# A change to a kernel

A Trainium2 kernel in raw Bass. Each change is traced through the code before it is run; then its result is given, and at the end why.

## The inputs

From the reference program:

~~~python
D_MODEL = 1024
BATCH = 1
SEQ = 256
DEPTH = 2
N_A_LAYERS = DEPTH // 2
N_B_LAYERS = DEPTH - N_A_LAYERS
POOL_WINDOWS = (2, 4, 8, 16)
N_POOL_GROUPS = len(POOL_WINDOWS)
POOL_GROUP = D_MODEL // N_POOL_GROUPS
HEAD_DIM = 64
N_HEADS = D_MODEL // HEAD_DIM
MOBA_BLOCK = 256
MOBA_TOPK = 3
Q_BLOCK = 128
NUM_BUCKETS = 32
MAX_DISTANCE = 128
D_FF = -(-8 * D_MODEL // (3 * 256)) * 256
EPS = 1e-6
N_MIXERS = 4
N_HEADS_GROUP = D_MODEL // (N_MIXERS * HEAD_DIM)
GROUP_WIDTH = N_HEADS_GROUP * HEAD_DIM
MIX_WIDTH = N_MIXERS * GROUP_WIDTH
Q_BLK = 128
GRID_W = 64
NA_ROWS = 8
NA_COLS = 16
DIFF_QK_DIM = HEAD_DIM // 2
DIL_PATTERNS = ((128, 1), (512, 4), (2048, 16))
MLA_Q_RANK = D_MODEL // 4
MLA_KV_RANK = D_MODEL // 8
MLA_NOPE = HEAD_DIM
MLA_ROPE = HEAD_DIM // 2
MLA_V = HEAD_DIM
ROPE_THETA = 10000.0
T5_BUCKETS = 32
T5_MAX_DIST = 1024
T5_HEADS = 2 * N_HEADS_GROUP
D_FF_2 = ((8 * D_MODEL + 3 * 256 - 1) // (3 * 256)) * 256
_drawn_inputs = setup_inputs
def setup_inputs(seed=0):
    out = dict(first_inputs(seed))
    for name, value in second_inputs(seed + 1).items():
        if name != "x":
            out[name + "_2"] = value
    return out
def setup_inputs(seed=0):
    import zlib
    import numpy as np
    out = dict(_drawn_inputs(seed))
    spreads = {}
    factors = {'kv_norm': 2.668, 'na_rpb_2': 4.45, 'mla_q_norm_2': 8.0, 'mla_kv_norm_2': 6.864}
    for name, (base, spread) in spreads.items():
        noise = np.random.default_rng([zlib.crc32(name.encode()), seed]).standard_normal(out[name].shape)
        drawn = base * np.exp(spread * noise) if base else spread * noise
        out[name] = __import__('jax').numpy.asarray(drawn.astype(out[name].dtype))
    for name, factor in factors.items():
        out[name] = (out[name] * factor).astype(out[name].dtype)
    return out
~~~

## The kernel

This version passes the check below. Parts that the changes do not touch are left out, as marked.

~~~python
import math
from contextlib import ExitStack
import numpy as np
import concourse.bass as bass
from concourse import mybir
F32 = mybir.dt.float32
F32R = mybir.dt.float32r
ALU = mybir.AluOpType
ACT = mybir.ActivationFunctionType
AX_X = mybir.AxisListType.X
P = 128
T = 256
D = 1024
TT = T // P
KC = D // P
# ... lines 16 to 25 left out
IDLE_MATMULS = (10, 5, 6, 5)
HD = 64
NBUCKET = 32
SEQ_D = 2 * T
MLA_QR, MLA_KVR, ROPE = 256, 128, 32
# ... lines 31 to 34 left out
BAND_W = P + 32
T5_ROW = 64
POOL_U = 0
FFN_U = [1, 50, 99, 148]
# ... lines 39 to 57 left out
def shape_constants():
# ... lines 59 to 86 left out
    first = np.clip(c - 8, 0, 48)[:, None]
    inside = (c[None, :] >= first) & (c[None, :] < first + 16)
    out["c_nmask"] = np.tile(np.where(inside, 0, NEG).astype(f)[:, ::-1], (2, 1))
    half = ROPE // 2
# ... lines 91 to 142 left out
def bass_two_stacks(nc, a, c, out):
    ctx = ExitStack()
    with ctx:
        def sb(name, shape, dt=F32):
            return ctx.enter_context(nc.sbuf_tensor(name, shape, dt))
        def sem(name):
            return ctx.enter_context(nc.semaphore(name))
# ... lines 150 to 152 left out
        x = sb("x", [P, TT, D])
        xn = sb("xn", [P, TT, D])
        gains = sb("gains", [P, 2, D])
        h_both = sb("h_both", [P, KC, 2, T], F32R)
        h_hi, h_lo = h_both[:, :, 0, :], h_both[:, :, 1, :]
# ... lines 158 to 162 left out
        vg = sb("vg", [P, 2, TT, 4 * HD])
# ... lines 164 to 168 left out
        ssq = sb("ssq", [P, TT, 2])
        usq = sb("usq", [P, TT])
# ... lines 171 to 179 left out
        msm = sb("msm", [P, TT, 2])
        tables = sb("tables", [T5_ROW + NBUCKET + 1, 24])
        gcol = sb("gcol", [P, KC])
        nmask = sb("nmask", [P, 64])
        rope = sb("rope", [P, T])
        rope_tok = sb("rope_tok", [P, TT, 2 * ROPE])
        krt = sb("krt", [P, TT, 2, ROPE])
# ... lines 187 to 194 left out
        band = band_flat[:, 0:4 * BAND_W]
        band_s = [band_flat[:, 4 * BAND_W:8 * BAND_W], band_flat[:, 8 * BAND_W:8 * BAND_W + 4 * P]]
# ... lines 197 to 199 left out
        pool_y = pr[:, 0:4, :, :].rearrange("p i a b -> p i (a b)")
# ... lines 201 to 213 left out
            return xn[:, 0, t * LAT_W:(t + 1) * LAT_W]
        latT_hi, latT_lo = o_hi[:, 0:3, :], o_hi[:, 3:6, :]
        ropet = pt[:, 2:4, :]
        dno = xn[:, 0, 0:HALF]
        dfm = xn[:, 1, 0:HALF]
        dsquare = xn[:, 0, HALF:D]
        x_gained = pr[:, 0:4, :, :].rearrange("p (t i) a b -> p t (i a b)", t=TT)
        bias_moba = bias[:, 0:16 * T].rearrange("p (h k) -> p h k", h=16)
        bias_diff = bias[:, 0:4 * 384].rearrange("p (h k) -> p h k", h=4)
        bias_dil = bias[:, 1536:3072].rearrange("p (h k) -> p h k", h=4)
        bias_na = bias[:, 3072:5120].rearrange("p (q h k) -> p q h k", q=2, h=4)
# ... lines 225 to 236 stand in the diff
        layer_in = [sem("layer_in0"), sem("layer_in1")]
        gains_in = [sem("gains_in0"), sem("gains_in1")]
        band_in = sem("band_in")
        scratch_out, bias_in, bias2_in, na_in = sem("scratch_out"), sem("bias_in"), sem("bias2_in"), sem("na_in")
        na_ready = sem("na_ready")
        diff_low, diff_in = sem("diff_low"), [sem("diff_in%d" % k) for k in range(4)]
        near_low, near_in = sem("near_low"), sem("near_in")
        consts_set, pad_set, vec_done, vec_out = sem("consts_set"), sem("pad_set"), sem("vec_done"), sem("vec_out")
        x_ready, squares, msq_ready, rstd_ready = sem("x_ready"), sem("squares"), sem("msq_ready"), sem("rstd_ready")
        xn_ready, xT_ready, hT_hi, hT_lo = sem("xn_ready"), sem("xT_ready"), sem("hT_hi"), sem("hT_lo")
        acc_ready = sem("acc_ready")
        scaled_ready = sem("scaled_ready")
        gate_sum, up_sum = sem("gate_sum"), sem("up_sum")
        silu_ready, glu_ready, act_hi, act_ready = sem("silu_ready"), sem("glu_ready"), sem("act_hi"), sem("act_ready")
        act_tile0 = sem("act_tile0")
        gate_up_tile0, act_transposed = sem("gate_up_tile0"), sem("act_transposed")
        proj_out, pair_tile0 = sem("proj_out"), sem("pair_tile0")
        key_half, keys_out = sem("key_half"), sem("keys_out")
        scores, maxed, exped, summed, normed = sem("scores"), sem("maxed"), sem("exped"), sem("summed"), sem("normed")
        transposed, pt_ready, pv_done = sem("transposed"), sem("pt_ready"), sem("pv_done")
        out_hi, out_lo = sem("out_hi"), sem("out_lo")
        mla_sq, mla_ms, mla_rs, mla_lat, mla_t, mla_tT, mla_tL = (sem("mla_sq"), sem("mla_ms"), sem("mla_rs"),
                                                          sem("mla_lat"), sem("mla_t"), sem("mla_tT"), sem("mla_tL"))
        latent_tile0 = sem("latent_tile0")
        mla_g, mla_rope, mla_qk, mla_copied = sem("mla_g"), sem("mla_rope"), sem("mla_qk"), sem("mla_copied")
        d_sq, d_red, d_ms, d_rs, d_n = sem("d_sq"), sem("d_red"), sem("d_ms"), sem("d_rs"), sem("d_n")
        d_copied, d_turned, d_back, d_hi = sem("d_copied"), sem("d_turned"), sem("d_back"), sem("d_hi")
        lam_r, lam_x, lam_done, vchain = sem("lam_r"), sem("lam_x"), sem("lam_done"), sem("vchain")
        pool_d, rpb_in, ones_set, zeros_set, warmed = sem("pool_d"), sem("rpb_in"), sem("ones_set"), sem("zeros_set"), sem("warmed")
        fin, stored = sem("fin"), sem("stored")
# ... lines 267 to 273 left out
        LAST_U = {1: POOL_U, 2: FFN_U[0] + 32, 3: MOBA_U + 15, 4: FFN_U[1] + 32, 6: MIX_U[0] + 15,
                  7: FFN_U[2] + 32, 8: MIX_U[1] + 15, 9: FFN_U[3] + 32}
# ... lines 276 to 289 left out
        for l in range(2):
            i0, q0, _ = stage_items(l)
            nt = 0
            for ev in mix_script():
                if ev[0] == "T":
                    first = item_of_head(ev[1])
                    for i in range(first, first + (2 if 8 <= ev[1] < 12 else 1)):
# ... lines 297 to 323 left out
        def k8(w, c0, width=FB):
# ... lines 325 to 353 left out
        def _(sp):
            def load(src, n, b=0, slot=None):
                if not (isinstance(n, int) and n < SLOTS and isinstance(b, int)):
                    sp.wait_ge(lo_ready, n - 2 + 3 * b)
# ... lines 358 to 361 left out
            def load_gain(j):
                if j >= 2:
# ... lines 364 to 366 left out
                    else:
                        sp.wait_ge(xn_ready, 4 * XN_NO[prev] + 4)
# ... lines 369 to 430 left out
            def load_layer(l):
                n = MIX_U[l] + UP_U
                sp.wait_ge(lo_ready, n - 2)
                wuq, wuk, wuv = up_weights(raw, l)
                u = a["w_uq_2"][l].rearrange("(k p) (h n) -> p k h n", p=P, h=4)
                for k in range(2):
                    for lo, hi, at in ((0, MLA_D, 0), (80, 96, 96), (64, 80, 112)):
                        sp.dma_start(wuq[:, k, :, at:at + hi - lo], u[:, k, :, lo:hi]).then_inc(layer_in[l], 16)
# ... lines 439 to 489 left out
        def _(pool):
# ... lines 491 to 497 left out
            def rsqrt(version):
                for t in range(TT):
# ... lines 500 to 512 left out
            def load_diff(n, items, done):
                to, order = (o_lo, (diff_hi, diff_hi, diff_lo, diff_lo)) if n == 5 else (o_hi, (diff_hi, diff_lo, diff_hi, diff_lo))
                for i in items:
                    c_, r = (i - 8) // 4, (i - 8) % 4
                    for b, part in enumerate(order):
                        pool.dma_start(to[32 * b:32 * b + 32, DIFF_SLOT[i - 8], :],
                                       part[n][32 * r:32 * r + 32, c_, :]).then_inc(done, 16)
# ... lines 520 to 540 left out
            for t in range(TT):
# ... lines 542 to 551 left out
        def _(act):
            def split(n, b=0):
                s = slot_of(n)
                act.wait_ge(raw_in[s], 16 * (n // SLOTS + 1 + b))
                if not (isinstance(b, int) and n + 3 * b < SLOTS):
                    act.wait_ge(units_used, n - 2 + 3 * b)
                w = width_of(n) if isinstance(n, int) else UNIT
                act.activation(whi[:, s, 0:w], raw[:, s, 0:w], ACT.Copy).then_inc(hi_ready, 1)
            def square(version, t, h, count=1):
# ... lines 561 to 566 left out
                    act.wait_ge(squares, part_no(version, t, h))
                act.activation(junk[:, :], x[:, t, h * HALF:(h + 1) * HALF], ACT.Square, scale=1.0 / 32,
                               accum_out=ssq[:, t, h:h + 1]).then_inc(squares, count)
            def h_out(j, t, h):
                dst = o_hi if j == 3 else h_hi
                act.wait_ge(xT_ready, 4 * (HT_NO[j] - 1) + 2 * t + h + 1)
                act.activation(dst[:, 4 * h:4 * h + 4, t * P:(t + 1) * P],
                               bank[2 * t + h][:, :].rearrange("p (c k) -> p c k", c=4), ACT.Copy).then_inc(hT_hi, 1)
            def norm(j, square_too=True, late_split=None, by_tile=False):
                by_tile = by_tile or late_split is not None
                for t in range(TT):
                    for h in range(2):
# ... lines 579 to 584 stand in the diff
                            h_out(j, 0, h)
                for t in range(1 if by_tile else 0, TT):
                    for h in range(2):
                        h_out(j, t, h)
            def ffn(f):
                u0, e0, g0 = FFN_U[f], NB * f, (NB - 1) * f
                norm([1, 4, 7, 9][f], late_split=u0 + 1, by_tile=True)
                if f == 0:
                    act.wait_ge(vec_done, 1)
                    act.activation(vecs[0:24, :], bank[6][0:24, :], ACT.Copy).then_inc(vec_out, 1)
                split(u0 + 2)
                if f == 0:
# ... lines 597 to 599 left out
                def first_silu(t):
# ... lines 601 to 606 left out
                    i = act.activation(pr[:, 0, t, :], bank[ACC[t]][:, pair_cols(FFN_U[f])[0]], ACT.Silu)
                    if t:
                        i.then_inc(silu_ready, 1)
                def first_act_hi():
                    act.wait_ge(act_transposed, f + 1)
                    act.activation(o_hi[:, 0:2, :], bank[ACC[2]][:, :].rearrange("p (c k) -> p c k", c=2), ACT.Copy).then_inc(act_hi, 1)
# ... lines 613 to 638 left out
            def proj_copy(no, n, dst, bk, scale=1.0):
                act.wait_ge(units_used, n + 1)
                act.activation(dst, bk, ACT.Copy, scale=scale).then_inc(proj_out, 1)
            def exps(i, item, biased, width0=T):
                act.wait_ge(maxed, i + 1)
                s = i % 8
                for q in range(2):
                    w = width0 if q == 0 else T
                    src = pr[:, s, q, 0:w] if biased else bank[i % 2][:, q * T:q * T + w]
                    e = act.activation(pr[:, s, q, 0:w], src, ACT.Exp, bias=negmax[:, s, q:q + 1],
                                       scale=-1.0 if biased else 1.0, accum_out=psumrow[:, s, q:q + 1])
                e.then_inc(exped, 1)
            def pt_copy(q, head, width):
# ... lines 652 to 654 left out
                act.activation(pt[:, head % 4, 0:width], bank[2 + q % 2][:, 0:width], ACT.Copy).then_inc(pt_ready, 1)
            def o_copy(no, nheads, bk, chunk):
                act.wait_ge(pv_done, nheads)
                act.activation(o_hi[:, chunk:chunk + 2, :], bank[bk][:, :].rearrange("p (c k) -> p c k", c=2),
                               ACT.Copy).then_inc(out_hi, 1)
            act.wait_ge(zeros_set, 1)
            act.activation(junk[:, 0:T], o_lo[:, 0, :].bitcast(F32), ACT.Square).then_inc(warmed, 1)
            act.wait_ge(warmed, 1)
            act.dma_start(band, c["c_band"].rearrange("p g n -> p (g n)")).then_inc(band_in, 16)
            for t in range(TT):
                square(0, t, 0, 2)
            act.wait_ge(gain_turned, 1)
            act.activation(gcol[:, :], bank[7][:, 0:KC], ACT.Copy).then_inc(gcol_ready, 1)
            def pool_whi(part):
# ... lines 669 to 683 stand in the diff
                if k == "kv_h":
                    norm(2, late_split=MOBA_U + 1)
                elif k == "q_h":
                    norm(3, False)
                elif k == "split":
                    split(MOBA_U + ev[1])
                elif k == "proj" and ev[1] < 12:
                    n = ev[1]
                    bk = bank[6 if n == 2 else 4 + n % 2]
                    if n in MOBA_V:
                        if n == 10:
                            act.wait_ge(pv_done, 8)
                        act.wait_ge(pair_tile0, n // 10 + 1)
                        for t in range(TT):
                            if t:
                                act.wait_ge(units_used, MOBA_U + n + 1)
                            i = act.activation(vg[:, :, t, :], bank[4 + t if n == 1 else 5 - t][:, :].rearrange("p (a n) -> p a n", a=2), ACT.Copy)
                        i.then_inc(proj_out, 2)
                    elif n in MOBA_Q:
                        g = MOBA_Q.index(n)
                        proj_copy(n, MOBA_U + n, qall[:, 2 * g:2 * g + 2, :].rearrange("p a b -> p (a b)"), bk[:, :], HD ** -0.5)
# ... lines 705 to 712 left out
            def mix(l):
# ... lines 714 to 716 left out
                if l == 0:
                    done = [16]
                    def square_x(t, h):
# ... lines 720 to 723 left out
                        act.activation(junk[:, :], x[:, t, h * HALF:(h + 1) * HALF], ACT.Square, scale=1.0 / 32,
                                       accum_out=ssq[:, t, h:h + 1]).then_inc(squares, 1)
                        done[0] += 1
                    def square_gained(t):
# ... lines 728 to 730 left out
                        act.activation(xn[:, t, :], x_gained[:, t, :], ACT.Square, scale=1.0 / 32,
# ... lines 732 to 747 left out
                for ev in mix_script():
# ... lines 749 to 754 left out
                    elif k == "proj":
                        n = ev[1]
                        bk = bank[mix_bank(n)]
                        if n < 11:
# ... lines 759 to 765 left out
                            scale = 1.0
                            if kind == 1:
                                scale = (ROPE if g == 1 else HD) ** -0.5
# ... lines 769 to 785 left out
                    elif k == "mla_T":
                        act.wait_ge(small_in, 15 * 16)
                        act.wait_ge(mla_t, l + 1)
                        for cc in range(3):
                            e = act.activation(latT_hi[:, cc, :], bank[cc // 2][:, (cc % 2) * T:(cc % 2 + 1) * T], ACT.Copy,
                                               scale=mlag[:, l, cc:cc + 1])
                        e.then_inc(mla_tT, 1)
                    elif k == "residual":
                        if l == 0:
                            for t in range(TT):
                                act.wait_ge(rstd_ready, tile_no(5, t) + 1)
                                for h in range(2):
                                    cols = slice(h * HALF, (h + 1) * HALF)
                                    act.activation(x[:, t, cols], x_gained[:, t, cols], ACT.Copy, scale=rstd[:, t:t + 1]).then_inc(x_ready, 1)
                    elif k == "mla_G":
# ... lines 801 to 808 left out
                        act.activation(vg[:, 0].rearrange("p a b -> p (a b)"), bank[6][:, :], ACT.Copy).then_inc(mla_copied, 1)
# ... lines 810 to 814 left out
                    elif k == "diff_copy":
                        act.wait_ge(pv_done, hd0 + 12)
                        act.activation(dfm, bank[6][:, :], ACT.Copy).then_inc(d_copied, 1)
                    elif k == "diff_stats":
                        act.wait_ge(d_turned, l + 1)
                        act.activation(dsquare, bank[7][:, :], ACT.Square, scale=HD ** -0.5).then_inc(d_sq, 1)
                    elif k == "diff_T":
                        act.wait_ge(d_back, l + 1)
                        act.wait_ge(lam_done, 2)
                        act.activation(o_hi[:, 2:4, :], bank[1][:, :].rearrange("p (c k) -> p c k", c=2),
                                       ACT.Copy, scale=subln_s[:, l:l + 1]).then_inc(d_hi, 1)
# ... lines 826 to 836 left out
        def _(dve):
# ... lines 838 to 842 left out
            def split(n, b=0):
                s = slot_of(n)
                dve.wait_ge(hi_ready, n + 1 + 3 * b)
                w = width_of(n) if isinstance(n, int) else UNIT
                dve.tensor_tensor(wlo[:, s, 0:w], raw[:, s, 0:w], whi[:, s, 0:w].bitcast(F32), ALU.subtract).then_inc(lo_ready, 1)
            def add_residual(version, t, h):
                if (t, h) == (1, 1):
                    dve.wait_ge(units_used, LAST_U[version] + 1)
                else:
                    dve.wait_ge(acc_ready, 3 * ACC_NO[version] + 2 * t + h + 1)
# ... lines 853 to 857 left out
            def mean_square(version, t):
                dve.wait_ge(squares, part_no(version, t, 1) + 1)
                if version:
                    dve.wait_ge(rstd_ready, tile_no(version - 1, t) + 1)
                dve.tensor_scalar(msq[:, t:t + 1], ssq[:, t, 0:1], ssq[:, t, 1:2], EPS, ALU.add, ALU.add).then_inc(msq_ready, 1)
            def normalise(j, t, h):
                if (t, h) == (0, 0):
                    dve.wait_ge(gains_in[j % 2], 16 * (j // 2 + 1))
                dve.wait_ge(rstd_ready, tile_no(NORM_X[j], t) + 1)
                if j in XN_NO and XN_NO[j] > 1:
                    dve.wait_ge(xT_ready, 4 * (HT_NO[j] - 2) + 2 * t + 2)
                cols = slice(h * HALF, (h + 1) * HALF)
                dst = x if j == 5 else xn
                done = x_ready if j == 5 else fin if j == 10 else xn_ready
                dve.scalar_tensor_tensor(out=dst[:, t, cols], in0=x[:, t, cols], scalar=rstd[:, t:t + 1],
                                         in1=gains[:, j % 2, cols], op0=ALU.mult, op1=ALU.mult).then_inc(done, 1)
            def h_lo_out(j, t, h):
                dst, hi = (o_lo, o_hi) if j == 3 else (h_lo, h_hi)
                dve.wait_ge(hT_hi, 4 * HT_NO[j] + 2 * t + h + 1)
                cols = (slice(None), slice(4 * h, 4 * h + 4), slice(t * P, (t + 1) * P))
                dve.tensor_tensor(dst[cols], bank[2 * t + h][:, :].rearrange("p (c k) -> p c k", c=4),
                                  hi[cols].bitcast(F32), ALU.subtract).then_inc(hT_lo, 1)
            def split_part(n, part, of):
                s = slot_of(n)
                width = width_of(n) // of
                cols = slice(part * width, (part + 1) * width)
                if part == 0:
                    dve.wait_ge(hi_ready, n + 1)
                i = dve.tensor_tensor(wlo[:, s, cols], raw[:, s, cols], whi[:, s, cols].bitcast(F32), ALU.subtract)
                if part == of - 1:
                    i.then_inc(lo_ready, 1)
            def split_half(n, part):
                split_part(n, part, 2)
            def kv_norm():
# ... lines 892 to 894 left out
                mean_square(2, 0)
                normalise(2, 0, 0)
                normalise(2, 0, 1)
# ... lines 898 to 903 left out
                mean_square(2, 1)
                normalise(2, 1, 0)
                normalise(2, 1, 1)
# ... lines 907 to 909 left out
            def mixer_norm():
# ... lines 911 to 913 left out
                mean_square(7, 0)
                normalise(8, 0, 0)
                normalise(8, 0, 1)
# ... lines 917 to 921 left out
                mean_square(7, 1)
                normalise(8, 1, 0)
                normalise(8, 1, 1)
                split(MIX_U[1] + 1)
                h_lo_out(8, 1, 0)
                h_lo_out(8, 1, 1)
            def lambdas():
                dve.wait_ge(small_in, 15 * 16)
                for l in range(2):
                    for r in range(2):
                        dve.tensor_tensor_reduce(lam_in[:, l, 64 * r:64 * r + 32], lam_in[:, l, 64 * r:64 * r + 32],
                                                 lam_in[:, l, 64 * r + 32:64 * r + 64], 1.0, 0.0, ALU.mult, ALU.add,
                                                 lam_s[:, l, r:r + 1]).then_inc(lam_r, 1)
                for l in range(2):
                    init = 0.8 - 0.6 * math.exp(-0.3 * l)
                    dve.wait_ge(lam_x, l + 1)
# ... lines 938 to 943 stand in the diff
                def pool_scale(t, h):
                    no = 2 * t + h
# ... lines 946 to 955 stand in the diff
                    xs = x[:, t, h * HALF:(h + 1) * HALF]
                    dve.wait_ge(pool_out, no + 1)
                    dve.tensor_tensor(xs, xs, pool_y[:, no, :], ALU.add).then_inc(x_ready, 1)
                def first_norm():
                    pool_scale(0, 0)
# ... lines 961 to 971 stand in the diff
                    h_lo_out(1, 0, 1)
                    mean_square(1, 1)
                    split_part(u0, 0, 4)
                    normalise(1, 1, 0)
                    normalise(1, 1, 1)
                    for part in range(1, 4):
                        split_part(u0, part, 4)
                    h_lo_out(1, 1, 0)
                    h_lo_out(1, 1, 1)
                    split(u0 + 1)
                def later_norm():
                    add_residual(NORM_X[j], 0, 0)
                    add_residual(NORM_X[j], 0, 1)
                    mean_square(NORM_X[j], 0)
                    normalise(j, 0, 0)
                    normalise(j, 0, 1)
# ... lines 988 to 991 left out
                    mean_square(NORM_X[j], 1)
                    normalise(j, 1, 0)
                    normalise(j, 1, 1)
# ... lines 995 to 1004 left out
                def first_glu():
                    for t in range(TT):
                        if t == 0:
                            dve.wait_ge(silu_ready, e0 + 1)
                        i = dve.tensor_tensor(pr[:, 1, t, :], pr[:, 0, t, :], bank[ACC[t]][:, pair_cols(FFN_U[f])[1]], ALU.mult)
                    i.then_inc(glu_ready, 1)
                def first_act_lo():
                    dve.wait_ge(act_hi, e0 + 1)
                    dve.tensor_tensor(o_lo[:, 0:2, :], bank[ACC[2]][:, :].rearrange("p (c k) -> p c k", c=2),
                                      o_hi[:, 0:2, :].bitcast(F32), ALU.subtract).then_inc(act_ready, 1)
                def halves(bk):
                    return banks[:, bk:bk + 2, :].rearrange("p j (a t) -> p j t a", a=2)
# ... lines 1017 to 1024 left out
                def glu(b, par):
# ... lines 1026 to 1028 left out
                    dve.tensor_tensor(act32, sil, up32.rearrange("p a b -> p (a b)"), ALU.mult).then_inc(glu_ready, 1)
# ... lines 1030 to 1036 left out
                    dve.tensor_tensor(lo, act32, hi.bitcast(F32), ALU.subtract).then_inc(act_ready, 1)
                def last_glu():
# ... lines 1039 to 1044 left out
                    for t in range(TT):
                        tok = slice(t * P, (t + 1) * P)
                        i = dve.tensor_reduce(up3[:, :, tok], halves(2)[:, :, tok, :], AX_X, ALU.add)
                        if t == 0:
                            then_wait(i)
                            then_wait(dve.tensor_tensor(act3[:, :, tok], sil3[:, :, tok], up3[:, :, tok], ALU.mult))
                            then_wait(dve.tensor_copy(o_hi[:, 0:2, tok], act3[:, :, tok]))
                        else:
                            i.then_inc(up_sum, 1)
                            dve.wait_ge(up_sum, g0 + b)
                            dve.tensor_tensor(act3[:, :, tok], sil3[:, :, tok], up3[:, :, tok], ALU.mult).then_inc(glu_ready, 1)
# ... lines 1056 to 1058 left out
                        dve.tensor_tensor(o_lo[:, 0:2, tok], act3[:, :, tok], o_hi[:, 0:2, tok].bitcast(F32),
                                          ALU.subtract).then_inc(act_ready if t else act_tile0, 1)
# ... lines 1061 to 1101 left out
            def normal(i, width0=T, lam=None):
# ... lines 1103 to 1105 left out
                if lam is None:
                    for q in range(2):
                        w = width0 if q == 0 else T
                        e = dve.tensor_scalar(pr[:, s, q, 0:w], pr[:, s, q, 0:w], rsum[:, s, q:q + 1], None, ALU.mult)
                    e.then_inc(normed, 1)
                else:
                    then_wait(dve.tensor_scalar(rsum[:, s, :], rsum[:, s, :], lam, None, ALU.mult))
                    dve.wait_ge(normed, i)
                    for q in range(2):
                        e = dve.scalar_tensor_tensor(out=pr[:, s - 1, q, :], in0=pr[:, s, q, :], scalar=rsum[:, s, q:q + 1],
                                                     in1=pr[:, s - 1, q, :], op0=ALU.mult, op1=ALU.add)
                    e.then_inc(normed, 1)
            def o_low(no, bk, chunk):
                dve.wait_ge(out_hi, no + 1)
                dve.tensor_tensor(o_lo[:, chunk:chunk + 2, :], bank[bk][:, :].rearrange("p (c k) -> p c k", c=2),
                                  o_hi[:, chunk:chunk + 2, :].bitcast(F32), ALU.subtract).then_inc(out_lo, 1)
# ... lines 1122 to 1125 left out
            def scaled_band(t):
# ... lines 1127 to 1129 left out
                if t == 0:
                    dve.tensor_scalar(band_s[0], band, rstd[:, 0:1], None, ALU.mult).then_inc(xn_ready, 2)
                    return
                src = band.rearrange("p (g n) -> p g n", g=4)
                dst = band_s[1].rearrange("p (g n) -> p g n", g=4)
                for to, at, width in ((0, P + 16, 16), (16, 16, P - 16)):
                    dve.tensor_scalar(dst[:, :, to:to + width], src[:, :, at:at + width], rstd[:, 1:2], None, ALU.mult).then_inc(xn_ready, 1)
            def second_half_square(t):
                dve.wait_ge(x_in[t], 16)
                dve.tensor_tensor_reduce(xn[:, 1, t * HALF:(t + 1) * HALF], x[:, t, HALF:], x[:, t, HALF:], 1.0 / D, 0.0,
                                         ALU.mult, ALU.add, ssq[:, t, 1:2]).then_inc(last_square, 1)
            second_half_square(0)
            dve.wait_ge(last_square, 1)
            mean_square(0, 0)
            scaled_band(0)
# ... lines 1145 to 1166 stand in the diff
                if k == "kv_h":
                    kv_norm()
                elif k == "q_norm":
                    for t in range(TT):
                        for h in range(2):
                            normalise(3, t, h)
                elif k == "q_h":
                    for t in range(TT):
                        for h in range(2):
                            h_lo_out(3, t, h)
                elif k == "split" and ev[1] < 17:
                    split(MOBA_U + ev[1])
# ... lines 1179 to 1202 left out
            def final_norm_1():
                gx, gz = gains[:, 1, :], gains[:, 0, :]
                def scaled(t, h):
# ... lines 1206 to 1209 left out
                    dve.tensor_tensor(x_gained[:, t, cols], x[:, t, cols], gx[:, cols], ALU.mult).then_inc(scaled_ready, 1)
                def mean_squares(t):
# ... lines 1212 to 1216 left out
                    dve.tensor_scalar(msq[:, 6 + t:7 + t], msq[:, t:t + 1], EPS, usq[:, t:t + 1], ALU.mult, ALU.add).then_inc(msq_ready, 1)
                def mixer_input(t, h):
# ... lines 1219 to 1223 left out
                    dve.scalar_tensor_tensor(out=xn[:, t, cols], in0=x_gained[:, t, cols], scalar=rstd[:, 6 + t:7 + t],
                                             in1=gz[:, cols], op0=ALU.mult, op1=ALU.mult).then_inc(xn_ready, 1)
# ... lines 1226 to 1245 left out
            def mix(l):
# ... lines 1247 to 1252 left out
                for ev in mix_script():
# ... lines 1254 to 1320 left out
                    elif k == "near_low":
                        n = ev[1]
                        dve.wait_ge(proj_out, p0 + n - 1)
                        dve.scalar_tensor_tensor(out=near_lo[l][n].bitcast(F32R).rearrange("p a b -> p (a b)"), in0=bank[mix_bank(n)][:, :],
                                                 scalar=1.0 if n == 2 else HD ** -0.5,
                                                 in1=near_hi[n].rearrange("p a b -> p (a b)"),
                                                 op0=ALU.mult, op1=ALU.subtract).then_inc(near_low, 1)
# ... lines 1328 to 1333 left out
                    elif k == "diff_low":
                        n = ev[1]
                        dve.wait_ge(proj_out, p0 + n - 1)
                        dve.scalar_tensor_tensor(out=diff_lo[n].bitcast(F32R).rearrange("p a b -> p (a b)"), in0=bank[mix_bank(n)][:, :],
                                                 scalar=1.0 if n == 5 else ROPE ** -0.5,
                                                 in1=diff_hi[n].rearrange("p a b -> p (a b)"),
                                                 op0=ALU.mult, op1=ALU.subtract).then_inc(diff_low, 1)
# ... lines 1341 to 1345 left out
                    elif k == "diff_norm":
                        dve.wait_ge(d_rs, l + 1)
                        dve.tensor_tensor(dno.rearrange("p (g n) -> p g n", n=HD), bank[7][:, :].rearrange("p (g n) -> p g n", n=HD),
                                          drs[:, :].unsqueeze(2).broadcast_to([P, 8, HD]), ALU.mult).then_inc(d_n, 1)
                    elif k == "diff_T":
                        dve.wait_ge(d_hi, l + 1)
                        dve.scalar_tensor_tensor(out=o_lo[:, 2:4, :].rearrange("p a b -> p (a b)"), in0=bank[1][:, :],
                                                 scalar=subln_s[:, l:l + 1],
                                                 in1=o_hi[:, 2:4, :].bitcast(F32).rearrange("p a b -> p (a b)"),
                                                 op0=ALU.mult, op1=ALU.subtract).then_inc(out_lo, 1)
# ... lines 1356 to 1369 left out
        def _(pe):
            def three(dst, ahi, alo, bhi, blo, first, last):
                pe.matmul(dst, ahi, bhi, start=first, stop=False)
                pe.matmul(dst, ahi, blo, start=False, stop=False)
                return pe.matmul(dst, alo, bhi, start=False, stop=last)
# ... lines 1375 to 1407 left out
            def first_feature_major(n, bk, src, j):
                hi, lo = w8(n)
                pe.wait_ge(lo_ready, n + 1)
                for kc in range(KC):
                    if kc % 4 == 0:
                        pe.wait_ge(hT_hi, 4 * HT_NO[j] + 3 + kc // 4)
# ... lines 1414 to 1419 left out
            def latent_pass(u0, t, h, w, kcs, first=False, last=False, j=None):
                for kc in kcs:
                    if j is not None and kc % 4 == 0:
                        pe.wait_ge(hT_hi, 4 * HT_NO[j] + 2 * t + kc // 4 + 1)
# ... lines 1424 to 1426 left out
            def latents(u0, j, done):
                pe.wait_ge(hi_ready, u0 + 2)
                latent_pass(u0, 0, h_hi, whi, range(KC), first=True, j=j)
                if j == 6:
                    pe.wait_ge(lo_ready, u0 + 1)
# ... lines 1432 to 1435 left out
                else:
                    pe.wait_ge(lo_ready, u0 + 1)
# ... lines 1438 to 1444 left out
                pe.wait_ge(lo_ready, u0 + 2)
                latent_pass(u0, 0, h_hi, wlo, range(LAT_K, KC), last=True).then_inc(done, 1)
                wait_h(j, 1)
                latent_pass(u0, 1, h_lo, whi, range(KC))
                latent_pass(u0, 1, h_hi, wlo, range(KC), last=True).then_inc(units_used, 2)
            def tile_pass(dst, t, h, w, first=False, last=False, kcs=range(KC)):
                for kc in kcs:
                    mm = pe.matmul(dst, h[:, kc, tile(t)], w[:, kc, :], start=(first and kc == 0), stop=(last and kc == KC - 1))
                return mm
            def pair_pass(n, bk, t, h, w, j=None, first=False, last=False):
                for kc in range(KC):
                    if first and kc % 4 == 0:
                        pe.wait_ge(hT_hi, 4 * HT_NO[j] + 2 * t + kc // 4 + 1)
                    mm = pe.matmul(bank[bk][:, :], h[:, kc, tile(t)], pair_of(w, n, kc),
                                   start=(first and kc == 0), stop=(last and kc == KC - 1))
                return mm
            def first_pair(n, bks, j, tile0_done):
                cols = pair_cols(n)
                pe.wait_ge(hi_ready, n + 2)
                pair_pass(n, bks[0], 0, h_hi, whi, j, first=True)
                wait_h(j, 0)
                pair_pass(n, bks[0], 0, h_lo, whi)
                pe.wait_ge(lo_ready, n + 1)
                tile_pass(bank[bks[0]][:, cols[0]], 0, h_hi, w8(n)[1], kcs=range(0, 4))
                transposes(j, 1, (0,))
                tile_pass(bank[bks[0]][:, cols[0]], 0, h_hi, w8(n)[1], kcs=range(4, KC))
                transposes(j, 1, (1,))
                pair_pass(n, bks[1], 1, h_hi, whi, j, first=True)
                pe.wait_ge(lo_ready, n + 2)
                tile_pass(bank[bks[0]][:, cols[1]], 0, h_hi, w8(n + 1)[1], last=True).then_inc(tile0_done, 1)
                wait_h(j, 1)
                pair_pass(n, bks[1], 1, h_lo, whi)
                pair_pass(n, bks[1], 1, h_hi, wlo, last=True).then_inc(units_used, 2)
            def last_two_by_tile(n, chunks, ready, j):
                for t in range(TT):
                    for i in range(2):
                        if t == 0:
                            pe.wait_ge(lo_ready, n + i + 1)
# ... lines 1483 to 1486 left out
            def token_major(n, bk, col, width, t, src, wcols):
                hi, lo = w8(n)
                for kc in range(KC):
                    mm = three(bank[bk][:, col:col + width], src[0][:, kc, t * P:(t + 1) * P], src[1][:, kc, t * P:(t + 1) * P],
                               hi[:, kc, wcols], lo[:, kc, wcols], kc == 0, kc == KC - 1)
                return mm
            def residual(n, chunks, src, first, last, tiles=range(TT), before_last=None):
                hi, lo = w2(n)
                for t in tiles:
                    for h in range(2):
                        if before_last is not None and h:
                            transposes(before_last, 0)
                        for k in range(2):
                            mm = three(bank[ACC[2 * t + h]][:, :], src[0][:, chunks + k, t * P:(t + 1) * P],
                                       src[1][:, chunks + k, t * P:(t + 1) * P], hi[:, k, h * HALF:(h + 1) * HALF],
                                       lo[:, k, h * HALF:(h + 1) * HALF], first and k == 0, last and k == 1)
                        if last and (t, h) != (1, 1):
                            mm.then_inc(acc_ready, 1)
# ... lines 1505 to 1507 left out
            def transposes(j, t, hs=range(2)):
                for h in hs:
                    pe.wait_ge(xn_ready, 4 * XN_NO[j] + 2 * t + h + 1)
                    if HT_NO[j] == 3:
                        pe.wait_ge(hT_lo, 4 * 2 + 2 * t + h + 1)
# ... lines 1513 to 1516 left out
            H = (h_hi, h_lo)
            O = (o_hi, o_lo)
            ALL = slice(0, T)
            def tile(t):
                return slice(t * P, (t + 1) * P)
            def wait_h(j, t):
                pe.wait_ge(hT_lo, 4 * HT_NO[j] + 2 * t + 2)
            def multiply_zeros(n, bk):
                for _i in range(n):
                    pe.matmul(bank[bk][:, :], o_lo[:, 0, 0:P], o_lo[:, 0:2, :], start=True, stop=True)
            pe.wait_ge(zeros_set, 1)
            multiply_zeros(IDLE_MATMULS[0], 6)
            pe.wait_ge(ident_in, 16)
# ... lines 1530 to 1565 stand in the diff
                g0 = (NB - 1) * f
                if f == 0:
                    transposes(j, 0)
                if f == 0:
                    banks_ = (ACC[0], ACC[1])
                    pe.wait_ge(hi_ready, u0 + 2)
                    pair_pass(u0, banks_[0], 0, h_hi, whi, j, first=True)
                    wait_h(j, 0)
                    pair_pass(u0, banks_[0], 0, h_lo, whi)
                    transposes(j, 1)
                    pair_pass(u0, banks_[1], 1, h_hi, whi, j, first=True)
                    pe.wait_ge(lo_ready, u0 + 1)
                    tile_pass(bank[banks_[0]][:, pair_cols(u0)[0]], 0, h_hi, w8(u0)[1])
                    wait_h(j, 1)
                    pair_pass(u0, banks_[1], 1, h_lo, whi)
                    pe.wait_ge(lo_ready, u0 + 2)
                    tile_pass(bank[banks_[0]][:, pair_cols(u0)[1]], 0, h_hi, w8(u0 + 1)[1], last=True).then_inc(gate_up_tile0, 1)
                    pair_pass(u0, banks_[1], 1, h_hi, wlo, last=True).then_inc(units_used, 2)
                else:
                    first_pair(u0, (ACC[0], ACC[1]), j, gate_up_tile0)
                def first_act_transposes():
                    pe.wait_ge(glu_ready, e0 + 1)
                    for jj in range(2):
                        for t in range(TT):
                            mm = pe.transpose(bank[ACC[2]][:, jj * T + t * P:jj * T + (t + 1) * P],
                                              pr[:, 1, t, jj * P:(jj + 1) * P], ident[:, :])
                    mm.then_inc(act_transposed, 1)
                def gate_up(b, off):
                    for u, summed in enumerate((gate_sum, up_sum)):
                        pe.wait_ge(lo_ready, u0 + 3 * b + u)
# ... lines 1596 to 1600 left out
                def down(b, par, k, first=False, last=False):
                    pe.wait_ge(act_ready, e0 + b + 1)
                    pe.wait_ge(lo_ready, k + 1)
                    used_slot = (u0 + 1) if not last else (u0 + 3 * NB - 1)
                    return residual(used_slot, 2 * par, O, first, last)
                gate_up(1, 1)
                used(down(0, 0, u0 + 4, first=True))
# ... lines 1608 to 1614 left out
                for t in range(TT):
                    if t == 0:
                        pe.wait_ge(act_ready, e0 + b)
                    pe.wait_ge(lo_ready, u0 + 2 + 3 * b + t)
# ... lines 1619 to 1621 left out
                    if t == 0:
                        pe.wait_ge(act_tile0, f + 1)
                        pe.wait_ge(lo_ready, u0 + 3 + 3 * b)
# ... lines 1625 to 1643 left out
            def transpose_head(q, i, causal):
                if q >= 2:
                    pe.wait_ge(pt_ready, q - 1)
                at = 0
# ... lines 1648 to 1670 left out
            for ev in moba_script():
# ... lines 1672 to 1674 left out
                elif k == "tile":
# ... lines 1676 to 1679 left out
                    else:
                        pe.wait_ge(proj_out, 6)
                        pe.wait_ge(lo_ready, MOBA_U + n + 2)
                        value_tile(MOBA_U + n, 5, 0).then_inc(pair_tile0, 1)
                elif k == "unit":
                    n = ev[1]
                    u = MOBA_U + n
                    if n < 14:
                        pe.wait_ge(lo_ready, u + 1)
# ... lines 1689 to 1745 left out
            def mix(l):
# ... lines 1747 to 1754 left out
                for ev in mix_script():
                    k = ev[0]
                    if k == "unit":
                        n = ev[1]
                        u = ring(l, n)
                        bk = mix_bank(n)
                        if 1 <= n < 13:
                            pe.wait_ge(lo_ready, u + 1)
# ... lines 1763 to 1796 left out
                    elif k == "mla_G":
                        pe.wait_ge(mla_tL, l + 1)
                        pe.wait_ge(lo_ready, u0 + UP_U + 1)
# ... lines 1800 to 1859 left out
                    elif k == "tile":
                        n, t = ev[1:]
                        if t == 0:
                            pe.wait_ge(lo_ready, ring(l, n) + 1)
# ... lines 1864 to 1911 left out
~~~

## The check

Each version is built for the chip and then run in the instruction-level simulator with its race detector on. The run must end, and the outputs must be finite and agree with the reference within bounds. A version can fail by a data race, a semaphore race, a deadlock, NaN or inf, wrong values, a read of memory that it has not written, or a refusal by the build. The simulator fills memory that was never written with NaN and refuses most reads of bytes that still belong to an earlier tile.

## Change 1, to the kernel above

~~~diff
--- before.py
+++ after.py
@@ -225,12 +225,14 @@
         banks = ctx.enter_context(nc.psum_tensor("bank", [P, 8, HALF], F32))
         bank = [banks[:, i, :] for i in range(8)]
         ACC = [4, 5, 6, 7]
+        POOL_ACC = [4, 5, 2, 3]
         vec_dram = nc.dram_tensor("vec_scratch", [24, SEQ_D], F32, kind="Internal")
         rpb_dram = nc.dram_tensor("rpb_scratch", [120, P], F32, kind="Internal")
         raw_in = [sem(f"raw_in{i}") for i in range(SLOTS)]
         hi_ready, lo_ready, units_used = sem("hi_ready"), sem("lo_ready"), sem("units_used")
         x_in = [sem("x_in0"), sem("x_in1")]
         small_in, scale_in, ident_in = sem("small_in"), sem("scale_in"), sem("ident_in")
+        pool_t0_hi, pool_t0_lo = sem("pool_t0_hi"), sem("pool_t0_lo")
         pool_w_in, pool_hi, pool_lo, pool_out = sem("pool_w_in"), sem("pool_hi"), sem("pool_lo"), sem("pool_out")
         gain_turned, gcol_ready, last_square = sem("gain_turned"), sem("gcol_ready"), sem("last_square")
         table_in, onehot_in = sem("table_in"), sem("onehot_in")
@@ -579,6 +581,8 @@
                         if square_too:
                             square(NORM_X[j], t, h)
                     if t == 0 and by_tile:
+                        if j == 1:
+                            split(FFN_U[0])
                         if late_split is not None:
                             split(late_split)
                         for h in range(2):
@@ -669,15 +673,26 @@
                 act.wait_ge((pool_w_in, raw_in[0])[part], 16)
                 cols = slice(part * UNIT // 2, (part + 1) * UNIT // 2)
                 act.activation(whi[:, 0, cols], raw[:, 0, cols], ACT.Copy).then_inc((pool_hi, hi_ready)[part], 1)
+            def pool_t0_h_hi(g):
+                act.wait_ge(pool_d, g + 1)
+                for k in range(2):
+                    i = act.activation(h_hi[:, 2 * g + k, 0:P], bank[g][:, k * P:(k + 1) * P], ACT.Copy, scale=gcol[:, 2 * g + k:2 * g + k + 1])
+                i.then_inc(pool_t0_hi, 1)
+            def pool_t1_h_hi(half):
+                act.wait_ge(pool_d, 4 + half + 1)
+                for k in range(4):
+                    c_ = 4 * half + k
+                    i = act.activation(h_hi[:, c_, P:2 * P], bank[6 + half][:, k * P:(k + 1) * P], ACT.Copy, scale=gcol[:, c_:c_ + 1])
+                i.then_inc(hT_hi, 2)
             act.wait_ge(gcol_ready, 1)
-            for k in range(4):
-                if k % 2 == 0:
-                    pool_whi(k // 2)
-                act.wait_ge(pool_d, k + 1)
-                for c_ in (2 * k, 2 * k + 1):
-                    i = act.activation(h_hi[:, c_, :], bank[k][:, (c_ % 2) * T:(c_ % 2 + 1) * T], ACT.Copy, scale=gcol[:, c_:c_ + 1])
-                i.then_inc(hT_hi, 1)
-            split(1)
+            pool_t0_h_hi(0)
+            pool_t0_h_hi(1)
+            pool_whi(0)
+            pool_t0_h_hi(2)
+            pool_t0_h_hi(3)
+            pool_whi(1)
+            pool_t1_h_hi(0)
+            pool_t1_h_hi(1)
             ffn(0)
             for ev in moba_script():
                 k = ev[0]
@@ -938,6 +953,22 @@
                     dve.tensor_scalar(neglam[:, l:l + 1], lam_e[:, l, 1:2], lam_e[:, l, 0:1], -init, ALU.subtract, ALU.add)
                     dve.tensor_scalar(subln_s[:, l:l + 1], subln[:, l:l + 1], 1.0 - init, None, ALU.mult).then_inc(lam_done, 1)
                 dve.wait_ge(lam_done, 2)
+            def pool_t0_h_lo(g):
+                dve.wait_ge(pool_t0_hi, g + 1)
+                for k in range(2):
+                    c_ = 2 * g + k
+                    i = dve.scalar_tensor_tensor(out=h_lo[:, c_, 0:P], in0=bank[g][:, k * P:(k + 1) * P],
+                                                 scalar=gcol[:, c_:c_ + 1], in1=h_hi[:, c_, 0:P].bitcast(F32),
+                                                 op0=ALU.mult, op1=ALU.subtract)
+                i.then_inc(pool_t0_lo, 1)
+            def pool_t1_h_lo(half):
+                dve.wait_ge(hT_hi, 2 * half + 2)
+                for k in range(4):
+                    c_ = 4 * half + k
+                    i = dve.scalar_tensor_tensor(out=h_lo[:, c_, P:2 * P], in0=bank[6 + half][:, k * P:(k + 1) * P],
+                                                 scalar=gcol[:, c_:c_ + 1], in1=h_hi[:, c_, P:2 * P].bitcast(F32),
+                                                 op0=ALU.mult, op1=ALU.subtract)
+                i.then_inc(hT_lo, 2)
             def ffn(f):
                 u0, e0, g0 = FFN_U[f], NB * f, (NB - 1) * f
                 j = [1, 4, 7, 9][f]
@@ -946,10 +977,10 @@
                     if no == 0:
                         dve.wait_ge(scale_in, 16)
                     if no < 3:
-                        dve.wait_ge(acc_ready, (1, 3, 2)[no])
+                        dve.wait_ge(acc_ready, (1, 2, 3)[no])
                     else:
                         dve.wait_ge(units_used, POOL_U + 1)
-                    dve.tensor_tensor(pool_y[:, no, :], bank[ACC[no]][:, :],
+                    dve.tensor_tensor(pool_y[:, no, :], bank[POOL_ACC[no]][:, :],
                                       pt[:, h, :], ALU.mult).then_inc(pool_out, 1)
                 def pool_add(t, h):
                     no = 2 * t + h
@@ -961,11 +992,13 @@
                     pool_add(0, 0)
                     pool_scale(0, 1)
                     pool_add(0, 1)
+                    pool_t1_h_lo(0)
+                    mean_square(1, 0)
+                    pool_t1_h_lo(1)
+                    normalise(1, 0, 0)
                     pool_scale(1, 0)
-                    mean_square(1, 0)
+                    normalise(1, 0, 1)
                     pool_add(1, 0)
-                    normalise(1, 0, 0)
-                    normalise(1, 0, 1)
                     pool_scale(1, 1)
                     pool_add(1, 1)
                     h_lo_out(1, 0, 0)
@@ -1145,22 +1178,19 @@
             second_half_square(1)
             dve.wait_ge(last_square, 2)
             mean_square(0, 1)
+            dve.wait_ge(gcol_ready, 1)
+            pool_t0_h_lo(0)
             scaled_band(1)
             def pool_wlo(part):
                 dve.wait_ge((pool_hi, hi_ready)[part], 1)
                 cols = slice(part * UNIT // 2, (part + 1) * UNIT // 2)
                 dve.tensor_tensor(wlo[:, 0, cols], raw[:, 0, cols], whi[:, 0, cols].bitcast(F32),
                                   ALU.subtract).then_inc((pool_lo, lo_ready)[part], 1)
-            dve.wait_ge(gcol_ready, 1)
-            for k in range(4):
-                if k % 2 == 0:
-                    pool_wlo(k // 2)
-                dve.wait_ge(hT_hi, k + 1)
-                for c_ in (2 * k, 2 * k + 1):
-                    i = dve.scalar_tensor_tensor(out=h_lo[:, c_, :], in0=bank[k][:, (c_ % 2) * T:(c_ % 2 + 1) * T],
-                                                 scalar=gcol[:, c_:c_ + 1], in1=h_hi[:, c_, :].bitcast(F32),
-                                                 op0=ALU.mult, op1=ALU.subtract)
-                i.then_inc(hT_lo, 1)
+            pool_t0_h_lo(1)
+            pool_wlo(0)
+            pool_t0_h_lo(2)
+            pool_t0_h_lo(3)
+            pool_wlo(1)
             ffn(0)
             for ev in moba_script():
                 k = ev[0]
@@ -1530,36 +1560,40 @@
             pe.wait_ge(gains_in[0], 16)
             pe.transpose(bank[7][:, 0:KC], gain_rows, ident[0:KC, 0:KC]).then_inc(gain_turned, 1)
             multiply_zeros(IDLE_MATMULS[1], 6)
-            for s in range(TT):
-                width, stride, at = (P, P, P) if s else (P + 16, BAND_W, 0)
-                pe.wait_ge(xn_ready, 2 * s + 2)
-                for g in range(4):
-                    for k in range(2):
-                        mm = pe.matmul(bank[g][:, k * T + at:k * T + at + width], x[:, s, g * 256 + k * P:g * 256 + (k + 1) * P],
-                                       band_s[s][:, g * stride:g * stride + width],
-                                       start=(s == 0 and k == 0), stop=(s == 1 and k == 1), skip_group_check=True)
-                    if s:
-                        mm.then_inc(pool_d, 1)
+            def window(bk, col, s, c_, at, width, first, last):
+                return pe.matmul(bank[bk][:, col:col + width], x[:, s, c_ * P:(c_ + 1) * P], band_s[s][:, at:at + width],
+                                 start=first, stop=last, skip_group_check=True)
+            pe.wait_ge(xn_ready, 2)
+            for g in range(4):
+                for k in range(2):
+                    mm = window(g, k * P, 0, 2 * g + k, g * BAND_W, P, k == 0, k == 1)
+                mm.then_inc(pool_d, 1)
+            for half in range(2):
+                for k in range(4):
+                    window(6 + half, k * P, 0, 4 * half + k, (2 * half + k // 2) * BAND_W + P, 16, k == 0, False)
+            pe.wait_ge(xn_ready, 4)
+            for half in range(2):
+                for k in range(4):
+                    mm = window(6 + half, k * P, 1, 4 * half + k, (2 * half + k // 2) * P, P, False, k == 3)
+                mm.then_inc(pool_d, 1)
             hi, lo = w8(POOL_U)
-            for t, g in ((0, 0), (1, 0), (0, 1), (1, 1), (0, 2), (0, 3), (1, 2), (1, 3)):
-                if t == 0:
-                    if g % 2 == 0:
-                        pe.wait_ge((pool_lo, lo_ready)[g // 2], 1)
-                    pe.wait_ge(hT_lo, g + 1)
+            for t, g in ((0, 0), (0, 1), (0, 2), (0, 3), (1, 0), (1, 1), (1, 2), (1, 3)):
+                if t == 0 and g % 2 == 0:
+                    pe.wait_ge((pool_lo, lo_ready)[g // 2], 1)
+                pe.wait_ge((pool_t0_lo, hT_lo)[t], g + 1)
                 for k in range(2):
-                    mm = three(bank[ACC[2 * t + g // 2]][:, (g % 2) * 256:(g % 2) * 256 + 256],
+                    mm = three(bank[POOL_ACC[2 * t + g // 2]][:, (g % 2) * 256:(g % 2) * 256 + 256],
                                h_hi[:, 2 * g + k, tile(t)], h_lo[:, 2 * g + k, tile(t)],
                                hi[:, 2 * g + k, :], lo[:, 2 * g + k, :], k == 0, k == 1)
                 if g % 2 and (t, g) != (1, 3):
                     mm.then_inc(acc_ready, 1)
             used(mm)
-            multiply_zeros(IDLE_MATMULS[2], 3)
+            multiply_zeros(IDLE_MATMULS[2], 0)
             pe.wait_ge(ones_set, 2)
             pe.wait_ge(table_in, 32)
             pe.wait_ge(onehot_in, 16)
-            pe.wait_ge(pool_out, 3)
             pe.matmul(bank[6][0:24, :], tables[:, :], onehots, start=True, stop=True).then_inc(vec_done, 1)
-            multiply_zeros(IDLE_MATMULS[3], 3)
+            multiply_zeros(IDLE_MATMULS[3], 0)
             def ffn(f):
                 u0, e0 = FFN_U[f], NB * f
                 j = [1, 4, 7, 9][f]
~~~

### Trace

1. The diff, in order:
   - POOL_ACC = [4, 5, 2, 3] is added.
   - Semaphores pool_t0_hi and pool_t0_lo are added.
   - `norm` gains `split(FFN_U[0])` for j == 1, replacing the removed `split(1)` before `ffn(0)`.
   - ACT gets pool_t0_h_hi (banks 0..3, h_hi token tile 0) and pool_t1_h_hi (banks 6, 7, tile 1), interleaved with pool_whi.
   - DVE gets the matching h_lo functions. pool_scale reads POOL_ACC with acc_ready (1, 2, 3).
   - first_norm is reordered, with pool_t1_h_lo inside it.
   - The DVE prologue moves `wait_ge(gcol_ready, 1)` ahead of scaled_band(1).
   - PE window matmuls go to banks 0..3 (tile 0) and 6, 7 (tile 1). The projection order changes. The zero multiplies go to bank 0, and the pool_out wait is removed.

2. Shapes of the window matmuls. Tile 0 writes bank g, columns 0..127 and 128..255, from band_s[0] at g*160, width 128. Tile 1 writes bank 6+half at k*128. The s=0 part has width 16 from g*160+128, ending at g*160+144, inside the row of 160. The s=1 part has width 128 from g*128. For half=1, k=3, g is 3 and the offset is 384, ending at 512. All are within range.

3. Do the start flags keep the sums? In bank 6, half 0, k=0 starts and clears the bank's bits, then sets columns 0..15. k=1..3 have start false on clear bits, so they overwrite 128..143, 256..271 and 384..399. The s=1 matmuls have start false: 16 columns of each group add and 112 overwrite. The Trainium skill's PSUM page gives this rule of add where the bit is set and overwrite where clear. In banks 0..3, k=0 clears and k=1 overwrites. The values hold.

4. Counts. pool_d reaches 4 after tile 0, then 5 and 6. ACT waits 1..4, then 5 and 6. hT_hi receives 2+2 = 4, the former total. DVE waits 2 and 4. hT_lo receives 2+2 = 4; PE tile 1 waits 1, 2, 3, 4, met by values 2 and 4. pool_t0_lo reaches 4 against PE waits 1..4. acc_ready increments come after (0,1), (0,3) and (1,1), so (1, 2, 3) matches banks 4, 5 and 2; bank 3 uses units_used. Each agrees.

5. Is there a cycle? DVE stops at pool_t0_h_lo(0) before scaled_band(1). It needs pool_t0_hi 1, which needs pool_d 1, which PE issues after xn_ready 2 from scaled_band(0). PE's tile 0 windows do not need xn_ready 4. pool_wlo(1) precedes first_norm, so PE can finish t=0 and give acc_ready 2 before DVE reaches pool_t1_h_lo(0). ACT issues both pool_t1_h_hi calls before ffn(0), so hT_hi 2 and 4 arrive. hi_ready runs 1 (pool_whi(1)), 2 (split(1)), 3 (late split), in unit order. `split(FFN_U[0])` follows the tile 0 squares, and mean_square(1, 0) precedes DVE's wait for it. No cycle shows.

6. Bank reuse by PE after the windows. Bank 2 is written at (t,g)=(1,0). Its tile 0 readers are ACT and then DVE, and PE has already waited pool_t0_lo 4 at (0,3). Bank 3 closes on the same wait. The zeros into bank 0 follow it too. The vector matmul into bank 6 follows the wait hT_lo ≥ 4 at (1,3), after ACT's and DVE's reads of bank 6; with the pool accumulator gone from bank 6, the lost pool_out wait protects nothing there.

7. Transposes into banks 2 and 3 for token tile 1 wait on xn_ready from normalise(1, 1, h). In DVE order this lies after both pool_scale(1, *) reads, whose pool_out was waited by pool_add. PE pair passes into bank 4 and bank 5 likewise follow the reads, through xn_ready for tile 0. These close.

8. x as matmul input against pool_add writing x: all window matmuls precede the pool matmuls on PE, and the skill's tensor page has matmuls complete in program order. acc_ready 1 therefore covers the windows. h_hi and h_lo overwrites by h_out wait on xT_ready, after the pool matmuls on PE. These close as well.

9. Who used bank 7 before the windows? PE does `pe.transpose(bank[7][:, 0:KC], ...)` with gain_turned. ACT waits gain_turned and runs `act.activation(gcol[:, :], bank[7][:, 0:KC], ACT.Copy).then_inc(gcol_ready, 1)`. The first new PE write to bank 7 is half=1, k=0, s=0: columns 0..15, overlapping columns 0..7 that ACT reads. Is that write ordered after the read?

10. Waits on PE between the transpose and that write: only `pe.wait_ge(xn_ready, 2)`. xn_ready 2 comes from scaled_band(0). Before it, DVE executes second_half_square(0), wait last_square 1, mean_square(0, 0). The latter needs squares for tile 0, supplied by ACT's first `square(0, t, 0, 2)`. ACT issues that square, then the tile 1 square, and only then the gain copy. So squares 2 says nothing of the copy. The visible operands of scaled_band(0) are band and rstd, not gcol; its omitted lines and the body of rsqrt cannot be read, but nothing printed ties them to gcol_ready.

11. Does the moved `dve.wait_ge(gcol_ready, 1)` cover it? It stands after scaled_band(0) and mean_square(0, 1), before scaled_band(1). It orders xn_ready 4, hence only the s=1 windows. The s=0 windows into bank 7 run ahead of `pe.wait_ge(xn_ready, 4)`. pool_d is produced by PE and gives PE no knowledge of ACT. In the old code the first later use of bank 7 was ACC[3] at (1,2), behind hT_lo waits that followed gcol_ready. The new placement loses that protection.

12. Could the gap matter in time? ACT's tile 1 square may be held back by the second half of x, or simply delay the copy, while tile 0's rstd and band allow PE to proceed. A PE write beside an ACT read in one bank and quadrant is also the bank collision that the PSUM page describes.

13. Weighing: counts, accumulation, deadlock and the other bank reuses close. What remains is the unordered pair on bank 7: ACT's gcol read and PE's 16-column window write. The forecast is a data race reported there, with uncertainty only from the omitted lines of scaled_band and rsqrt.

Verdict before the run: it fails with a data race (chance of passing: 21 in 100).

### Result

The version failed with a data race.

~~~text
PsumBankConflict: PSUM bank conflict (core 0): PE WRITE(bank) and the earlier Activation READ(bank) both use PSUM bank 7, partitions 0-31, and nothing orders them: the earlier instruction is Activation instruction #5 and engine PE is only synchronized with Activation instructions through #3.
Prior Instruction I-703 : ACT Activation wait:S[gain_turned]>=1 out=[dt.float32@gcol_set:[[8, 128], [1, 8]]] in=[dt.float32@bank_set+3584:[[4096, 128], [1, 8]], 0, 1, 0] func=ActivationFunctionType.Copy  update:S[gcol_ready]++1
Current Instruction I-3690 :  PE Matmult out=[dt.float32@bank_set+3584:[[4096, 128], [1, 16]]] in=[dt.float32@qall_set+1088:[[2048, 128], [1, 16]], dt.float32@x_set+512:[[2048, 128], [1, 128]]] start_tensor_calc=True stop_tensor_calc=False tile_size=(128, 128) tile_position=(0, 0) 
~~~

## Trying a fix

Steps 9 to 11 found it. ACT I-703 reads bank 7, partitions 0-31; PE I-3690 writes its 16 columns after syncing only through Activation #3, while the copy is #5. A repair must make PE wait on `gcol_ready` before those windows.

~~~diff
--- before.py
+++ after.py
@@ -1569,4 +1569,5 @@
                     mm = window(g, k * P, 0, 2 * g + k, g * BAND_W, P, k == 0, k == 1)
                 mm.then_inc(pool_d, 1)
+            pe.wait_ge(gcol_ready, 1)
             for half in range(2):
                 for k in range(4):
~~~

The copy that raises `gcol_ready` reads bank 7, so PE's wait orders the first window write after that read. The copy needs only the earlier `gain_turned` and ACT's initial squares, so no cycle arises. No count changes, and the windows into banks 0 to 3 stay ahead of the wait. The remaining risk is a second conflict in the left-out lines, hidden by the first; the printed bank, `x` and `h_both` reuses look ordered. Chance of passing: 88 in 100.

The patched version passed the check.

The pass confirms that ordering PE behind ACT's gain copy is enough in the simulator; the patched version was not run on a chip. The patch cures the fault and keeps the whole change. It orders slightly more than the fault needs: the four 16-column windows into bank 6 wait too, though the copy does not touch that bank. The forecast's "needs only" is too narrow: ACT also passes `act.wait_ge(zeros_set, 1)` and `act.wait_ge(warmed, 1)` before the copy; neither closes a cycle. The claim also rested on the left-out lines of `square`; the run, which ended, settles that. "A repair must" is too strict: by the printed code, the gain transpose and copy could instead have used bank 4, which PE first writes after a `pool_t0_lo` wait that follows `gcol_ready`. That was not run.

## Why change 1 failed

The rule comes from the Trainium skill's PSUM page: two engines that use one bank and quadrant must be ordered, whichever bytes they touch. Before the change, the windows used banks 0..3, and PE first reused bank 7 behind `hT_lo` waits that depended on `gcol`. A chip could suffer too: overlap raises PSUM_COLLISION and can corrupt the read, and an earlier write would replace the gains.

The trace in hindsight. The forecast was right. Step 9 found the pair by asking what had used bank 7 before, and steps 10 and 11 decided it; those deciding steps hold. Step 10 leaned on the left-out lines of `scaled_band` and `rsqrt`, and the message settles that doubt by showing that PE had not synchronized with the copy. Step 7 takes the transposes' banks from `h_out`, since their own lines are left out. Step 8 is wrong that `h_out` overwrites `h_lo`: `h_lo_out` on DVE does, and it waits on `hT_hi`, which `h_out` raises after its `xT_ready` wait, so the conclusion stands. Step 12's account of timing is a guess that no run measures. The pass of the patched version fits the closings in steps 3 to 8.

To carry over. When a change moves matmul output into another PSUM bank or earlier in time, find the last read or write of that bank and quadrant on every other engine, and check that a wait ahead of the first new write, not merely a later one, follows that access, directly or through other semaphores.
